# A change to a kernel

A Trainium2 kernel in Tile. Each change is traced through the code before it is run; then its result is given, and at the end why.

## The inputs

From the reference program:

~~~python
D_MODEL = 1024
BATCH = 1
SEQ = 256
DEPTH = 2
N_HYB = (DEPTH + 1) // 2
N_REC = DEPTH // 2
NORM_EPS = 1e-6
CONV_K = 4
D_FF = 2816
D_SSM = D_MODEL
SSM_HEAD_DIM = 64
SSM_HEADS = D_SSM // SSM_HEAD_DIM
SSM_GROUPS = 2
SSM_STATE = 128
SSM_CONV_DIM = D_SSM + 2 * SSM_GROUPS * SSM_STATE
SSD_CHUNK = 128
FOX_HEAD_DIM = 128
FOX_HEADS = 8
D_FOX = FOX_HEADS * FOX_HEAD_DIM
Q_BLOCK = 128
HYB_IN = D_SSM + SSM_CONV_DIM + SSM_HEADS + 3 * D_FOX + FOX_HEADS
D_RNN = D_MODEL
RNN_BLOCKS = 8
RNN_BLOCK = D_RNN // RNN_BLOCKS
RG_LRU_C = 8.0
kernel_name = "hybrid_ssd_fox_rglru_macaron_sandwich"
~~~

The reference program's inputs, by name, type and shape:

~~~text
x: float32 [1, 256, 1024]
norm_g: float32 [2, 6, 1024]
ffn_w_in: float32 [2, 2, 1024, 5632]
ffn_w_out: float32 [2, 2, 2816, 1024]
hyb_w_in: float32 [1, 1024, 5656]
ssm_conv_w: float32 [1, 4, 1536]
ssm_conv_b: float32 [1, 1536]
ssm_dt_bias: float32 [1, 16]
ssm_a_log: float32 [1, 16]
ssm_d: float32 [1, 16]
ssm_norm_g: float32 [1, 1024]
fox_b_f: float32 [1, 8]
hyb_w_out: float32 [1, 2048, 1024]
rec_w_in: float32 [1, 1024, 2048]
rec_conv_w: float32 [1, 4, 1024]
rec_conv_b: float32 [1, 1024]
rec_w_a: float32 [1, 8, 128, 128]
rec_b_a: float32 [1, 1024]
rec_w_x: float32 [1, 8, 128, 128]
rec_b_x: float32 [1, 1024]
rec_lambda: float32 [1, 1024]
rec_w_out: float32 [1, 1024, 1024]
~~~

## The kernel

This version passes the check below. Parts that the changes do not touch are left out, as marked.

~~~python
from contextlib import ExitStack
import concourse.bass as bass
import concourse.tile as tile
from concourse import mybir
from concourse.masks import make_causal_mask, make_identity, make_upper_triangular
from concourse._compat import with_exitstack
F32 = mybir.dt.float32
F32R = mybir.dt.float32r
BF16 = mybir.dt.bfloat16
AF = mybir.ActivationFunctionType
ALU = mybir.AluOpType
AX = mybir.AxisListType
PSUM = bass.MemoryType.PSUM
P = 128
NT = 2
DM = 1024
KT = DM // P
DFF = 2816
NF = DFF // P
HEADS = 16
FOX = 8
EPS = 1e-6
NEG = -1e30
SLAB = 1024
NA = 3
# ... lines 26 to 32 stand in the diff
    def out(f):
        plan.append(("O", ph, f, 0))
        if f < NF - DEFER:
            plan.append(("O", ph, f, 1))
        else:
            late.append(f)
    for f in range(NA, NF):
        plan.append(("B", ph, f))
        for _ in range(2 if len(pend) > 1 else 1):
            out(pend.pop(0))
        pend.append(f)
    plan.append(("O", ph, late.pop(0), 1))
    plan += [("O", ph, NF - 1, 0), ("END", ph, 0)]
    return plan + [("O", ph, f, 1) for f in late + [NF - 1]] + [("END", ph, 1)]
def out_plan(ph, n, defer):
    plan = []
    for k in range(n):
        plan.append(("O", ph, k, 0))
        if k < n - defer:
            plan.append(("O", ph, k, 1))
    plan.append(("END", ph, 0))
    return plan + [("O", ph, k, 1) for k in range(n - defer, n)] + [("END", ph, 1)]
# ... lines 55 to 62 stand in the diff
        plan += [("Q", ph, h), ("K", ph, h)]
    return plan + out_plan(ph, 16, DEFER - 1)
def rec_plan(ph):
    plan = [("RA", ph, c, t) for cs in ((0, 1, 2), (3,)) for t in range(NT) for c in cs]
    plan += [("GATE", ph, n) for n in range(8)]
    return plan + out_plan(ph, 8, DEFER - 1)
def slabs_of(op):
# ... lines 70 to 85 stand in the diff
    wp = ctx.enter_context(tc.tile_pool(name="wp", bufs=1))
    work = ctx.enter_context(tc.tile_pool(name="work", bufs=1))
# ... lines 88 to 94 stand in the diff
            n *= size
        clock[0] += n * (1 if rhs.dtype == F32R and n >= 256 else 4) / 2400.0
        pe.matmul(ps, lhsT=lhsT, rhs=rhs, start=start, stop=stop)
    def flip(ps, src):
# ... lines 99 to 106 stand in the diff
        item = [clock[0], gen]
        later.append(item)
        step(item)
    def catch_up():
        while later:
            item = min(later, key=lambda i: i[0])
            if item[0] > clock[0]:
                break
# ... lines 115 to 121 stand in the diff
        return psa.tile([P, 512], F32, name="side")
    xs = []
    for t in range(NT):
        xt = res.tile([P, DM], F32, name=f"x{t}")
        sp.dma_start(xt, x_in[t * P:(t + 1) * P, :])
        xs.append(xt)
    ident = const.tile([P, P], F32, name="ident")
    make_identity(nc, ident)
    plans = []
    for ph, what in enumerate(PHASES):
        plans.append({"ffn": ffn_plan, "hyb": hyb_plan, "rec": rec_plan}[what[0]](ph))
    order, where = [], {}
    for plan in plans:
        for op in plan:
            for key in slabs_of(op):
                if key not in where:
                    where[key] = len(order)
                    order.append(key)
    def slab_src(key):
        kind, ph = key[0], key[1]
        what = PHASES[ph]
        if kind == "I":
            return ffn_in[what[1], what[2], key[2], key[3]]
        if kind == "O":
            if what[0] == "ffn":
                return ffn_out[what[1], what[2], key[2]]
            return (hyb_out if what[0] == "hyb" else rec_out)[key[2]]
        if kind == "V":
            return hyb_v[key[2], key[3]]
        if kind == "RA":
# ... lines 152 to 169 stand in the diff
            late = is_late(key)
            if late and key[1] not in pools:
                break
# ... lines 173 to 195 stand in the diff
        dve.tensor_tensor(dst, ps[:, 0:256], tmp, op=ALU.add)
    def mm_wide(ps, steps):
        n = len(steps)
        for k, (sh, sl, mhl, mh) in enumerate(steps):
            wide = lambda: mm(ps, sh, mhl, k == 0, k == n - 1)
            if k < n - 1:
                wide()
            mm(ps[:, 0:256], sl, mh, False, False)
            if k == n - 1:
# ... lines 205 to 210 stand in the diff
    dve.memset(powers[:, 0:1], -0.5)
    dve.memset(powers[:, 1:2], 0.5)
    def rstd_of(dst, ms, weight):
        pool.tensor_scalar(dst, ms[:, 0:1], ms[:, 1:2], EPS / weight ** 2, op0=ALU.add, op1=ALU.add)
        pool.tensor_tensor(dst, dst, powers[:, 0:1], op=ALU.pow)
    state = {}
    def g_tile(l, j, name):
# ... lines 218 to 231 stand in the diff
            ms = mean_square([xt[:, 0:512], xt[:, 512:1024]], 1.0)
            r = work.tile([P, 1], F32, name="r", bufs=4)
            rstd_of(r, ms, 1.0)
# ... lines 235 to 243 stand in the diff
                flip(ps[:, k * P:(k + 1) * P], xn[h][:, k * P:(k + 1) * P])
            with tc.high_priority(offset=400):
# ... lines 246 to 251 stand in the diff
    def finish(ph, t, acc, weight):
        xt = xs[t]
# ... lines 254 to 268 stand in the diff
                if last:
                    sp.dma_start(out[t * P:(t + 1) * P, cols], xt[:, cols])
# ... lines 271 to 282 stand in the diff
            wc = slice(h * 512, (h + 1) * 512)
            i = 0
# ... lines 285 to 290 stand in the diff
        mm_wide(ps, [(w_[:, 0, c], w_[:, 1, c], xT[:, k, :, :], xT[:, k, 0, :]) for k, (w_, c) in enumerate(cols)])
        return ps
    def a_tile(xT, t, s):
        ps = rot()
        tt = slice(t * P, (t + 1) * P)
        steps = []
        for k in range(KT):
            c = slice((k % 4) * 256, (k % 4 + 1) * 256)
            w = s[k // 4]
            steps.append((xT[:, k, 0, tt], xT[:, k, 1, tt], w[:, :, c], w[:, 0, c]))
        mm_wide(ps, steps)
        return ps
    def run_ffn(ph, plan, xT, weight, hid):
        n_hid = DEFER + 2
        hidden, accs, made = {}, {}, set()
        def hidden_tile(f):
            if f not in hidden:
                hidden[f] = [hid.tile([P, NT * P], F32R, name="hid", bufs=2 * n_hid) for _ in range(2)]
            return hidden[f]
        def hidden_of(f, t, ps):
            if True:
                sg = hid.tile([P, 256], F32, name="sg", bufs=2)
                halves(sg, ps)
# ... lines 314 to 320 stand in the diff
                cols = slice(t * P, (t + 1) * P)
                split_to(ht[0][:, cols], ht[1][:, cols], pt[:, 0:P])
                made.add((f, t))
        for op in plan:
            kind = op[0]
            s = slabs(op)
            catch_up()
            if kind == "A":
                f, t = op[2], op[3]
                until(lambda: (ph, t) in normed)
                spawn(hidden_of(f, t, a_tile(xT, t, s)))
            elif kind == "B":
                f = op[2]
                pg, pu = (b_tile(xT, None, [(s[k // 4], slice((k % 4) * 256 + off, (k % 4) * 256 + off + P))
                                            for k in range(KT)]) for off in (0, P))
                sg = hid.tile([P, 256], F32, name="sg", bufs=2)
                up = hid.tile([P, 256], F32, name="up", bufs=2)
                halves(sg, pg)
                act.activation(sg, sg, func=AF.Silu)
                halves(up, pu)
                dve.tensor_tensor(up, sg, up, op=ALU.mult)
                ht = hidden_tile(f)
                split_to(ht[0], ht[1], up)
                made.update({(f, 0), (f, 1)})
            elif kind == "O":
                f, t = op[2], op[3]
                until(lambda: (f, t) in made)
                if t not in accs:
# ... lines 349 to 364 left out
    def softplus(dst, u, n, pool_):
# ... lines 366 to 375 left out
        dve.scalar_tensor_tensor(e, e, 1.0, z, op0=ALU.add, op1=ALU.mult)
        dve.tensor_scalar(s, u, 0.0, None, op0=ALU.max)
        dve.scalar_tensor_tensor(dst, e, 2.0, s, op0=ALU.mult, op1=ALU.add)
    def conv(src, wts, dst):
        act.activation(dst, src, func=AF.Identity, scale=wts[:, 3:4], bias=wts[:, 4:5])
        for j in (2, 1, 0):
            s = 3 - j
            dve.scalar_tensor_tensor(dst[:, s:256], src[:, 0:256 - s], wts[:, j:j + 1], dst[:, s:256],
                                     op0=ALU.mult, op1=ALU.add)
    def over(ap, n):
        return ap.unsqueeze(2).broadcast_to([P, ap.shape[1], n])
    def each(ap, n):
        return ap.unsqueeze(1).broadcast_to([P, n, ap.shape[1]])
    def run_out(ph, op, n, src, accs, parts, mp, slab):
# ... lines 390 to 395 stand in the diff
        if t not in accs:
            accs[t] = [side(), side()]
        out_step(accs[t], k, t, n, parts[k], slab)
    def run_hyb(ph, plan, xT, mp):
        y = mp.tile([P, 8, 256], F32, name="y")
        o = mp.tile([P, 8, 256], F32, name="o")
        dsk = mp.tile([P, 8], F32, name="dsk")
        act.dma_start(dsk, d_rep)
        gs = mp.tile([P, 8], F32, name="gs")
        act.dma_start(gs, ssm_g)
        cs = mp.tile([P, 64], F32, name="cs")
        dt = mp.tile([P, NT, 24], F32, name="dt")
        dec = mp.tile([P, HEADS], F32, name="dec")
        rows = tc.dram_tile([24, 256], F32, name="rows")
        at_pool = tc.tile_pool(name="at", bufs=1)
        at = at_pool.__enter__()
        v = [at.tile([P, DM], F32, name=f"v{t}") for t in range(NT)]
        sd_pool = tc.tile_pool(name="sd", bufs=1)
        sd = sd_pool.__enter__()
        xc = sd.tile([P, 8, 256], F32, name="xc")
# ... lines 416 to 431 stand in the diff
        csT = sd.tile([24, 256], F32, name="csT")
        cbm = sd.tile([P, 4, P], F32, name="cbm")
        btok = sd.tile([P, 2, P], F32, name="btok")
# ... lines 435 to 441 stand in the diff
            for t in range(NT):
                dve.scalar_tensor_tensor(d[:, t, 0:HEADS], dt[:, t, 0:HEADS], -1.0, am, op0=ALU.mult, op1=ALU.mult)
# ... lines 444 to 450 stand in the diff
            mm(ps[:, 24:48], ones, d0f, False, True)
            mm(ps[:, 48:64], ones, d[:, 0, 0:HEADS], True, True)
            dve.tensor_copy(cs, ps[:, 0:64])
            dve.tensor_tensor(dec, cs[:, 48:64], cs[:, 0:HEADS], op=ALU.subtract)
            act.activation(dec, dec, func=AF.Exp)
            pt = temp()
            mm(pt[0:24, 0:P], d[:, 0, :], upper, True, True)
            mm(pt[0:24, P:256], d[:, 1, :], upper, True, False)
            mm(pt[0:24, P:256], d0f, ones, False, True)
            dve.tensor_copy(csT, pt[0:24, 0:256])
# ... lines 461 to 467 stand in the diff
                    c = slice(t * P, (t + 1) * P)
                    j = 2 * t + g
                    mm(ps[:, j * P:(j + 1) * P], bc[:, g, c], bc[:, 2 + g, c], True, True)
            dve.tensor_tensor(cbm, ps.rearrange("p (j c) -> p j c", j=4), each(upper, 4), op=ALU.mult)
            pb = temp()
            for g in range(2):
                flip(pb[:, g * P:(g + 1) * P], bc[:, g, 0:P])
# ... lines 475 to 483 stand in the diff
                px = temp()
                for j in range(4):
                    flip(px[:, j * P:(j + 1) * P], xc[:, 4 * g + j, t * P:(t + 1) * P])
                X.append(sd.tile([P, 8, 64], F32, name=f"X{t}"))
# ... lines 488 to 494 stand in the diff
            act.copy(st, pst.rearrange("p (h c) -> p h c", h=8))
            for q in range(2):
                h0 = 8 * g + 4 * q
                ca = sd.tile([P, 4, 256], F32, name="ca")
                act.dma_start(ca, rows[h0:h0 + 4, :].rearrange("h t -> (h t)").unsqueeze(0).broadcast_to([P, 4 * 256]))
                gm = []
                for t in range(NT):
                    m = sd.tile([P, 4, P], F32, name="gm", bufs=2)
                    for j in range(4):
                        dve.tensor_scalar(m[:, j, :], ca[:, j, t * P:(t + 1) * P], cs[:, 24 * t + h0 + j:24 * t + h0 + j + 1], 0.0,
                                          op0=ALU.subtract, op1=ALU.min)
                    act.activation(m, m, func=AF.Exp)
                    dve.tensor_tensor(m, m, each(cbm[:, 2 * t + g, :], 4), op=ALU.mult)
                    gm.append(m)
# ... lines 509 to 519 stand in the diff
                        mm(py[r, 0:P], X[0][:, h, :], gm[0][:, j, :], True, True)
                        mm(py[r, P:256], X[1][:, h, :], gm[1][:, j, :], True, False)
                        mm(py[r, P:256], st[:, h, :], ce[:, j, :], False, True)
                    sk = at.tile([P, 256], F32, name="src", bufs=2)
                    dve.scalar_tensor_tensor(sk, xc[:, c, :], dsk[:, c:c + 1], py[:, 0:256], op0=ALU.mult, op1=ALU.add)
                    dve.tensor_tensor(y[:, c, :], y[:, c, :], sk, op=ALU.mult)
            done.add(("scan", g))
            tot = at.tile([P, 256], F32, name="src", bufs=2)
            for j in range(4):
                sq = tot if j == 0 else at.tile([P, 256], F32, name="th", bufs=2)
# ... lines 530 to 536 stand in the diff
            rr = at.tile([P, NT], F32, name="rr", bufs=2)
            dve.tensor_scalar(rr, ps[:, 0:NT], 1.0 / 512.0, 4.0 * EPS, op0=ALU.mult, op1=ALU.add)
            pool.tensor_tensor(rr, rr, powers[:, 0:1].broadcast_to([P, NT]), op=ALU.pow)
            dg = []
# ... lines 541 to 547 stand in the diff
            for j in range(4):
                c = 4 * g + j
                dve.scalar_tensor_tensor(y[:, c, :], y[:, c, :], gs[:, c:c + 1], pr[:, 0:256], op0=ALU.mult, op1=ALU.mult)
                done.add(("out", c))
            done.add(("ssd", g))
            if {("ssd", 0), ("ssd", 1)} <= done:
                sd_pool.__exit__(None, None, None)
        def fox(h):
            qT, kT = qk.pop(("Q", h)), qk.pop(("K", h))
            cumf = at.tile([P, 256], F32, name="cumf", bufs=2)
            act.dma_start(cumf, rows[HEADS + h:HEADS + h + 1, :].broadcast_to([P, 256]))
            m = at.tile([P, 3 * P], F32, name="m", bufs=2)
# ... lines 560 to 566 stand in the diff
            dve.scalar_tensor_tensor(m, ps[:, 0:3 * P], 128.0 ** -0.5, m, op0=ALU.mult, op1=ALU.add)
            mx, sm = at.tile([P, 2], F32, name="mx", bufs=2), at.tile([P, 2], F32, name="sm", bufs=2)
            spans = (slice(0, P), slice(P, 3 * P))
            for t, c in enumerate(spans):
                dve.tensor_reduce(mx[:, t:t + 1], m[:, c], axis=AX.X, op=ALU.max, negate=True)
                act.activation(m[:, c], m[:, c], func=AF.Exp, bias=mx[:, t:t + 1], accum_out=sm[:, t:t + 1])
# ... lines 573 to 585 stand in the diff
            mm(po[:, P:256], v[0][:, hc], pT[:, P:2 * P], True, False)
            mm(po[:, P:256], v[1][:, hc], pT[:, 2 * P:3 * P], False, True)
# ... lines 588 to 594 stand in the diff
        for op in plan:
            kind = op[0]
            s = slabs(op)
            catch_up()
# ... lines 599 to 636 stand in the diff
                k = op[2]
                until(lambda: ("out", k) in done)
                run_out(ph, op, 16, y[:, k, :] if k < 8 else o[:, k - 8, :], accs, parts, mp, s[0])
            else:
                finish(ph, op[2], accs[op[2]], 1.0)
    def run_rec(ph, plan, xT, mp):
        hs = mp.tile([P, 8, 256], F32, name="hs")
        gt = mp.tile([P, 8, 256], F32, name="gt")
# ... lines 645 to 650 left out
        act.dma_start(wx, rec_wx)
        hb = lr.tile([P, 8, 2], F32, name="hb")
        dve.tensor_scalar(hb, rv[:, :, 5:7], 0.5, None, op0=ALU.mult)
        lm, ls = lr.tile([P, 8], F32, name="lm"), lr.tile([P, 8], F32, name="ls")
        dve.tensor_scalar(lm, rv[:, :, 7], -1.0, None, op0=ALU.mult)
        softplus(ls, lm, 8, lr)
        dve.tensor_scalar(ls, ls, -4.0, None, op0=ALU.mult)
        xr = lr.tile([P, 8, 256], F32, name="xr")
# ... lines 659 to 666 stand in the diff
            act.copy(xr[:, 2 * c:2 * c + 2, t * P:(t + 1) * P], pt[:, 0:256].rearrange("p (j c) -> p j c", j=2))
            done.add(("x", c, t))
            if {("x", c, 0), ("x", c, 1)} <= done and c % 2:
                spawn(lru(2 * c - 2))
# ... lines 671 to 677 stand in the diff
            a = lr.tile([P, 4, 256], F32, name="a")
            b = lr.tile([P, 4, 256], F32, name="b")
            for j in range(4):
# ... lines 681 to 687 stand in the diff
                act.activation(r[:, j, :], pr[:, 0:256], func=AF.Tanh, scale=0.5, bias=hb[:, n, 0:1])
                act.activation(i[:, j, :], pi[:, 0:256], func=AF.Tanh, scale=0.5, bias=hb[:, n, 1:2])
                dve.tensor_scalar(r[:, j, :], r[:, j, :], 1.0, ls[:, n:n + 1], op0=ALU.add, op1=ALU.mult)
                dve.scalar_tensor_tensor(i[:, j, :], i[:, j, :], 1.0, c[:, j, :], op0=ALU.add, op1=ALU.mult)
            act.activation(a, r, func=AF.Exp)
            act.activation(r, r, func=AF.Tanh, scale=-1.0)
            act.activation(b, a, func=AF.Square)
            dve.scalar_tensor_tensor(b, b, 1.0, r, op0=ALU.add, op1=ALU.mult)
            act.activation(b, b, func=AF.Sqrt, scale=0.25)
            dve.tensor_tensor(b, b, i, op=ALU.mult)
            for j in range(4):
# ... lines 699 to 710 stand in the diff
        for op in plan:
            kind = op[0]
            s = slabs(op)
            catch_up()
# ... lines 715 to 724 stand in the diff
                until(lambda: ("out", k) in done)
                run_out(ph, op, 8, gt[:, k, :], accs, parts, mp, s[0])
            else:
                finish(ph, op[2], accs[op[2]], 1.0)
    def run(ph, xT):
        what = PHASES[ph]
        l, j = gsrc[ph]
        state["g_post"] = g_tile(l, j + 1, "g_post")
        if ph + 1 < len(PHASES):
            state["g_pre"] = g_tile(gsrc[ph + 1][0], gsrc[ph + 1][1], "g_pre")
        with ExitStack() as mine:
            mp = mine.enter_context(tc.tile_pool(name=f"ph{ph}", bufs=1))
            if what[0] == "ffn":
                pools[ph] = mp
# ... lines 739 to 743 left out
    for ph in range(len(PHASES)):
        xT = run(ph, xT)
_OUT = (256, 1024)
def _arrays(inp):
    import numpy as np
    a = {k: np.asarray(v) for k, v in inp.items()}
    c = np.ascontiguousarray
    L = a["ffn_w_in"].shape[0]
    w = a["ffn_w_in"].reshape(L, 2, 2, 4, P, 2, NF, P)
    ffn_in = c(w.transpose(0, 1, 6, 2, 4, 3, 5, 7)).reshape(L, 2, NF, 2, P, SLAB)
    ffn_out = a["ffn_w_out"].reshape(L, 2, NF, P, DM)
    hw = a["hyb_w_in"][0]
    def cols(m):
        n = m.shape[1] // P
        return c(m.reshape(KT, P, n, P).transpose(2, 1, 0, 3)).reshape(n, P, SLAB)
    def wide(m):
# ... lines 760 to 765 stand in the diff
        "x": a["x"].reshape(256, DM),
# ... lines 767 to 775 stand in the diff
        "d_rep": chan(np.repeat(a["ssm_d"][0], 64)[None], 8)[:, :, 0],
        "ssm_g": chan(a["ssm_norm_g"], 8)[:, :, 0],
        "hyb_out": a["hyb_w_out"][0].reshape(16, P, DM),
        "rec_a": wide(rw[:, 1024:]),
        "rec_cols": cols(rw[:, :1024]),
        "rec_vec": np.concatenate([chan(a["rec_conv_w"][0], 8)] + [chan(a[n], 8) for n in
                                  ("rec_conv_b", "rec_b_a", "rec_b_x", "rec_lambda")], axis=2),
        "rec_wa": a["rec_w_a"][0].transpose(1, 0, 2),
        "rec_wx": a["rec_w_x"][0].transpose(1, 0, 2),
        "rec_out": a["rec_w_out"][0].reshape(8, P, DM),
    }
def kernel(**inputs):
    import numpy as np
# ... lines 789 to 791 left out
    arrays, args = {}, []
    for name, a in _arrays(inputs).items():
        a = np.ascontiguousarray(a)
        arrays[f"in_{name}_dram"] = a
        args.append(nc.dram_tensor(f"in_{name}_dram", a.shape, mybir.dt.from_np(a.dtype), kind="ExternalInput").ap())
    args.append(nc.dram_tensor("out_0_dram", _OUT, F32, kind="ExternalOutput").ap())
# ... lines 798 to 801 left out
~~~

## The check

Each version is built for the chip and then run in the instruction-level simulator with its race detector on. The run must end, and the outputs must be finite and agree with the reference within bounds. A version can fail by a data race, a semaphore race, a deadlock, NaN or inf, wrong values, a read of memory that it has not written, or a refusal by the build. The simulator fills memory that was never written with NaN and refuses most reads of bytes that still belong to an earlier tile. Tile gives a tile its slot at its first write; tiles of one tag take their slots in the order in which the code first writes them, while other ready work may be reordered; a deadlock over slots is found when the kernel is built.

## Change 1, to the kernel above

~~~diff
--- before.py
+++ after.py
@@ -26,7 +26,7 @@
 DEFER = 7
 LATE = 5
 LOOKAHEAD = 6
-LAG_NORM, LAG_HID, LAG_RNN = 6.3, 2.6, 2.6
+MARGIN = 0.4
 def ffn_plan(ph):
     plan = [("A", ph, f, t) for t in range(NT) for f in range(NA)]
     pend, late = list(range(NA)), []
@@ -55,8 +55,8 @@
 def hyb_plan(ph):
     plan = []
     for t in range(NT):
-        plan += [("V", ph, c, t) for c in range(3)] + [("DTF", ph, t)]
-    plan += [("V", ph, 3, t) for t in range(NT)]
+        plan += [("V", ph, c, t) for c in range(3)]
+    plan += [("DTF", ph, 0)] + [("V", ph, 3, t) for t in range(NT)]
     plan += [("XBC", ph, c) for c in (8, 9, 10, 11, 0, 1, 2, 3, 4, 5, 6, 7)]
     plan += [("Z", ph, c) for c in range(8)]
     for h in range(FOX):
@@ -70,16 +70,40 @@
     kind, ph = op[0], op[1]
     if kind in ("A", "B", "V", "RA"):
         return [(kind if kind in ("V", "RA") else "I", ph, op[2], j) for j in range(2)]
-    if kind in ("XBC", "Z", "Q", "K", "GATE", "O"):
+    if kind in ("DTF", "XBC", "Z", "Q", "K", "GATE", "O"):
         return [(kind, ph, op[2])]
     return []
 PHASES = (("ffn", 0, 0), ("hyb", 0), ("ffn", 0, 1), ("ffn", 1, 0), ("rec", 0), ("ffn", 1, 1))
 @with_exitstack
 def hybrid_trunk(ctx: ExitStack, tc: tile.TileContext, x_in, norm_g, ffn_in, ffn_out,
-                 hyb_cols, hyb_v, hyb_dtf, conv_s, bias_dtf, a_log, d_rep, ssm_g, hyb_out,
+                 hyb_cols, hyb_v, conv_s, bias_dtf, a_log, d_rep, ssm_g, hyb_out,
                  rec_a, rec_cols, rec_vec, rec_wa, rec_wx, rec_out, out):
     nc = tc.nc
-    pe, act, dve, pool, sp = nc.tensor, nc.scalar, nc.vector, nc.gpsimd, nc.sync
+    pe, sp = nc.tensor, nc.sync
+    clock, later, ready_at = [0.0], [], [0.0]
+    class Timed:
+        def __init__(self, engine, rates):
+            self.engine, self.rates, self.at = engine, rates, 0.0
+        def __getattr__(self, name):
+            call = getattr(self.engine, name)
+            if name not in self.rates:
+                return call
+            def timed(dst, *args, **kw):
+                n = 1
+                for size in dst.shape[1:]:
+                    n *= size
+                fixed, per = self.rates[name]
+                self.at = max(self.at, clock[0], ready_at[0]) + fixed + per * n
+                if not kw.pop("aside", False):
+                    ready_at[0] = self.at + 0.1
+                return call(dst, *args, **kw)
+            return timed
+    act = Timed(nc.scalar, {"copy": (0.1, 0.00083), "activation": (0.2, 0.00083)})
+    dve = Timed(nc.vector, {"tensor_tensor": (0.07, 0.00104), "scalar_tensor_tensor": (0.13, 0.00104),
+                            "tensor_scalar": (0.13, 0.00052), "tensor_copy": (0.07, 0.00052),
+                            "tensor_reduce": (0.4, 0.0), "tensor_tensor_scan": (0.07, 0.00208), "reciprocal": (0.1, 0.006)})
+    pool = Timed(nc.gpsimd, {"tensor_tensor": (0.2, 0.17), "tensor_scalar": (0.2, 0.001),
+                             "scalar_tensor_tensor": (0.2, 0.002)})
     const = ctx.enter_context(tc.tile_pool(name="const", bufs=1))
     res = ctx.enter_context(tc.tile_pool(name="res", bufs=1))
     rawp = ctx.enter_context(tc.tile_pool(name="rawp", bufs=1))
@@ -88,7 +112,6 @@
     psr = ctx.enter_context(tc.tile_pool(name="psr", bufs=4, space=PSUM))
     psa = ctx.enter_context(tc.tile_pool(name="psa", bufs=4, space=PSUM))
     ctx.enter_context(tc.manual_schedule(engines={mybir.EngineType.PE}))
-    clock, later = [0.0], []
     def mm(ps, lhsT, rhs, start, stop):
         n = 1
         for size in rhs.shape[1:]:
@@ -99,8 +122,10 @@
         clock[0] += 0.11
         pe.transpose(ps, src, ident)
     def step(item):
+        ready_at[0] = clock[0] + 0.2
         try:
-            item[0] = clock[0] + next(item[1])
+            next(item[1])
+            item[0] = ready_at[0] + MARGIN
         except StopIteration:
             later.remove(item)
     def spawn(gen):
@@ -115,7 +140,9 @@
             step(item)
     def until(done):
         while not done():
-            step(min(later, key=lambda i: i[0]))
+            item = min(later, key=lambda i: i[0])
+            clock[0] = max(clock[0], item[0])
+            step(item)
     def rot():
         return psr.tile([P, 512], F32, name="rot")
     def side():
@@ -152,18 +179,19 @@
             return rec_a[key[2], key[3]]
         if kind == "GATE":
             return rec_cols[key[2]]
-        return hyb_cols[{"Z": 0, "XBC": 8, "Q": 20, "K": 28}[kind] + key[2]]
+        return hyb_cols[{"Z": 0, "XBC": 8, "Q": 20, "K": 28, "DTF": 36}[kind] + key[2]]
     def is_late(key):
         what = PHASES[key[1]][0]
         return key[0] == "O" and (what == "ffn" or key[2] >= {"hyb": 16, "rec": 8}[what] - LATE)
     split, ready = {}, [0]
     pools, held_pool = {}, []
-    hold = []
-    def behind(ins):
-        for h in hold:
+    hold, norms, splits = [], set(), []
+    def behind(ins, firsts):
+        for h in firsts:
             if h.ins.engine == ins.ins.engine:
                 tc.add_manual_dep(ins.ins, h.ins.name, mybir.DependencyInfo(
-                    mybir.DependencyClass.NoSync, mybir.DependencyReason.DATA), reason="split after the norms")
+                    mybir.DependencyClass.NoSync, mybir.DependencyReason.DATA), reason="norms and splits in turn")
+        return ins
     def prepare(n):
         while ready[0] < min(n, len(order)):
             key = order[ready[0]]
@@ -173,23 +201,19 @@
             ready[0] += 1
             raw = rawp.tile([P, SLAB], F32, name="raw", bufs=4)
             sp.dma_start(raw, slab_src(key))
-            n = 8 if not late else 7 if PHASES[key[1]][0] == "ffn" else LATE
-            w = (pools[key[1]] if late else wp).tile([P, 2, SLAB], F32R, name="w", bufs=n)
-            behind(act.copy(w[:, 0, :], raw))
-            behind(dve.tensor_tensor(w[:, 1, :], raw, w[:, 0, :].bitcast(F32), op=ALU.subtract))
+            slots = 8 if not late else 7 if PHASES[key[1]][0] == "ffn" else LATE
+            w = (pools[key[1]] if late else wp).tile([P, 2, SLAB], F32R, name="w", bufs=slots)
+            hi = behind(act.copy(w[:, 0, :], raw, aside=True), hold)
+            lo = behind(dve.tensor_tensor(w[:, 1, :], raw, w[:, 0, :].bitcast(F32), op=ALU.subtract, aside=True), hold)
+            splits[:] = [hi, lo]
             split[key] = w
     def slabs(op):
         keys = slabs_of(op)
         if keys:
-            prepare(max(where[k] for k in keys) + 1 + LOOKAHEAD)
+            if is_late(keys[0]):
+                until(lambda: op[1] in pools)
+            prepare(max(where[k] for k in keys) + 1 + (0 if norms else LOOKAHEAD))
         return [split[k] for k in keys]
-    def mm3(ps, pairs):
-        n = 3 * len(pairs)
-        i = 0
-        for lh, ll, rh, rl in pairs:
-            for a, b in ((lh, rh), (lh, rl), (ll, rh)):
-                mm(ps, a, b, i == 0, i == n - 1)
-                i += 1
     def halves(dst, ps):
         tmp = work.tile([P, 256], F32, name="half", bufs=2)
         act.copy(tmp, ps[:, 256:512])
@@ -205,6 +229,7 @@
                 wide()
             elif k == n // 2 - 1:
                 catch_up()
+        ready_at[0] = clock[0] + 0.2
     def split_to(hi, lo, src):
         return act.copy(hi, src), dve.tensor_tensor(lo, src, hi.bitcast(F32), op=ALU.subtract)
     powers = const.tile([P, 2], F32, name="powers")
@@ -218,14 +243,14 @@
         g = work.tile([P, DM], F32, name=name, bufs=1)
         sp.dma_start(g, norm_g[l, j:j + 1, :].broadcast_to([P, DM]))
         return g
-    def mean_square(src_halves, weight):
+    def mean_square(src_halves, weight, firsts=()):
         ms = work.tile([P, 2], F32, name="ms", bufs=4)
         for h, src in enumerate(src_halves):
             junk = work.tile([P, 512], BF16, name="junk", bufs=1)
-            act.activation(junk, src, func=AF.Square, scale=1.0 / (32.0 * weight), accum_out=ms[:, h:h + 1])
+            behind(act.activation(junk, src, func=AF.Square, scale=1.0 / (32.0 * weight), accum_out=ms[:, h:h + 1]), firsts)
         return ms
     normed = set()
-    def pre_norm(ph, t, xT, lag):
+    def pre_norm(ph, t, xT):
         xt = xs[t]
         xn = []
         with tc.high_priority(offset=400):
@@ -235,9 +260,9 @@
             for h in range(2):
                 cols = slice(h * 512, (h + 1) * 512)
                 xn.append(work.tile([P, 512], F32, name="xn", bufs=3))
-                held = dve.scalar_tensor_tensor(xn[h], xt[:, cols], r, state["g_pre"][:, cols], op0=ALU.mult, op1=ALU.mult)
-        hold[:] = [held]
-        yield lag
+                dve.scalar_tensor_tensor(xn[h], xt[:, cols], r, state["g_pre"][:, cols], op0=ALU.mult, op1=ALU.mult)
+        norms.add((ph, t))
+        yield
         for h in range(2):
             ps = rot()
             for k in range(4):
@@ -246,6 +271,7 @@
                 dst = [xT[:, 4 * h:4 * h + 4, j, t * P:(t + 1) * P] for j in range(2)]
                 held = split_to(dst[0], dst[1], ps.rearrange("p (k c) -> p k c", k=4))
         hold[:] = held
+        norms.discard((ph, t))
         normed.add((ph, t))
     def new_xT():
         return res.tile([P, KT, 2, NT * P], F32R, name="xT")
@@ -254,15 +280,17 @@
         last = ph == len(PHASES) - 1
         upto = [where[k] for op in (plans[ph + 1][:2 * NA] if not last else []) for k in slabs_of(op)]
         prepare(max(upto, default=0) + 1)
+        ready_at[0] = clock[0] + 0.2
         with tc.high_priority(offset=400):
-            ms = mean_square(acc, weight)
+            firsts = splits + hold
+            ms = mean_square(acc, weight, firsts)
             r = work.tile([P, 1], F32, name="r", bufs=4)
             rstd_of(r, ms, weight)
             hg = []
             for h in range(2):
                 cols = slice(h * 512, (h + 1) * 512)
                 hg.append(work.tile([P, 512], F32, name="xn", bufs=3))
-                dve.tensor_tensor(hg[h], acc[h], state["g_post"][:, cols], op=ALU.mult)
+                behind(dve.tensor_tensor(hg[h], acc[h], state["g_post"][:, cols], op=ALU.mult), firsts)
             for h in range(2):
                 cols = slice(h * 512, (h + 1) * 512)
                 dve.scalar_tensor_tensor(xt[:, cols], hg[h], r, xt[:, cols], op0=ALU.mult, op1=ALU.add)
@@ -271,12 +299,12 @@
         if not last:
             if t == 0:
                 state["xT_next"] = new_xT()
-            spawn(pre_norm(ph + 1, t, state["xT_next"], LAG_NORM))
+            spawn(pre_norm(ph + 1, t, state["xT_next"]))
     gsrc = [(0, 0), (0, 2), (0, 4), (1, 0), (1, 2), (1, 4)]
     state["g_pre"] = g_tile(0, 0, "g_pre")
     xT = new_xT()
     for t in range(NT):
-        spawn(pre_norm(0, t, xT, 0.0))
+        spawn(pre_norm(0, t, xT))
     def out_step(acc, k, t, n, act_hl, w):
         cols = slice(t * P, (t + 1) * P)
         for h in range(2):
@@ -285,6 +313,31 @@
             for a, b in ((0, 0), (0, 1), (1, 0)):
                 mm(acc[h], act_hl[a][:, cols], w[:, b, wc], k == 0 and i == 0, k == n - 1 and i == 2)
                 i += 1
+    def b_one(xT, w):
+        ps = rot()
+        n = 0
+        for k in range(KT):
+            c = slice(k * P, (k + 1) * P)
+            for a, b in ((0, 0), (0, 1), (1, 0)):
+                mm(ps[:, 0:256], w[:, a, c], xT[:, k, b, :], n == 0, n == 3 * KT - 1)
+                n += 1
+            if k == KT // 2 - 1:
+                catch_up()
+        ready_at[0] = clock[0] + 0.2
+        return ps[:, 0:256]
+    def a_one(xT, t, s):
+        ps = rot()
+        tt = slice(t * P, (t + 1) * P)
+        n = 0
+        for k in range(KT):
+            c = slice((k % 4) * 256, (k % 4 + 1) * 256)
+            for a, b in ((0, 0), (0, 1), (1, 0)):
+                mm(ps[:, 0:256], xT[:, k, a, tt], s[k // 4][:, b, c], n == 0, n == 3 * KT - 1)
+                n += 1
+            if k == KT // 2 - 1:
+                catch_up()
+        ready_at[0] = clock[0] + 0.2
+        return ps[:, 0:256]
     def b_tile(xT, w, cols=None):
         ps = rot()
         cols = cols or [(w, slice(k * P, (k + 1) * P)) for k in range(KT)]
@@ -314,7 +367,7 @@
                 h32 = hid.tile([P, 256], F32, name="h32", bufs=2)
                 act.activation(h32[:, 0:P], sg[:, 0:P], func=AF.Silu)
                 dve.tensor_tensor(h32[:, P:256], h32[:, 0:P], sg[:, P:256], op=ALU.mult)
-                yield LAG_HID
+                yield
                 pt = rot()
                 flip(pt[:, 0:P], h32[:, P:256])
                 ht = hidden_tile(f)
@@ -390,6 +443,7 @@
         k, t = op[2], op[3]
         if k not in parts:
             keep = k >= n - DEFER + 1
+            until(lambda: not keep or ph in pools)
             parts[k] = [(pools[ph] if keep else mp).tile([P, 256], F32R, name="os", bufs=2 * DEFER - 2 if keep else 4)
                         for _ in range(2)]
             split_to(parts[k][0], parts[k][1], src)
@@ -416,16 +470,11 @@
         bc = sd.tile([P, 4, 256], F32, name="bc")
         cw = sd.tile([P, 12, 5], F32, name="cw")
         act.dma_start(cw, conv_s)
-        dve.tensor_scalar(cw, cw, 0.5, None, op0=ALU.mult)
         bias = sd.tile([P, 24], F32, name="bias")
         act.dma_start(bias, bias_dtf.broadcast_to([P, 24]))
         am = sd.tile([P, HEADS], F32, name="am")
         act.dma_start(am, a_log.broadcast_to([P, HEADS]))
         act.activation(am, am, func=AF.Exp)
-        wd = sd.tile([P, KT, 24], F32, name="wd")
-        act.dma_start(wd, hyb_dtf)
-        wdh, wdl = sd.tile([P, KT, 24], F32R, name="wdh"), sd.tile([P, KT, 24], F32R, name="wdl")
-        split_to(wdh, wdl, wd)
         u = sd.tile([P, NT, 24], F32, name="u")
         d = sd.tile([P, NT, 24], F32, name="d")
         d0f = sd.tile([P, 24], F32, name="d0f")
@@ -435,7 +484,15 @@
         accs, parts, qk, done = {}, {}, {}, set()
         def temp():
             return rot() if accs else side()
-        def gates():
+        def gates(praw):
+            ut = sd.tile([24, 256], F32, name="ut")
+            dve.tensor_copy(ut, praw[0:24, :])
+            yield
+            pu = temp()
+            for t in range(NT):
+                clock[0] += 0.11
+                pe.transpose(pu[:, 24 * t:24 * t + 24], ut[:, t * P:(t + 1) * P], ident[0:24, 0:24])
+            dve.tensor_tensor(u, pu[:, 0:48].rearrange("p (t c) -> p t c", t=NT), each(bias, NT), op=ALU.add)
             fcol = slice(HEADS, HEADS + FOX)
             dve.tensor_scalar(u[:, :, fcol], u[:, :, fcol], -1.0, None, op0=ALU.mult)
             softplus(dt.rearrange("p t c -> p (t c)"), u.rearrange("p t c -> p (t c)"), NT * 24, sd)
@@ -444,7 +501,7 @@
             dve.tensor_scalar(d[:, :, fcol], dt[:, :, fcol], -1.0, None, op0=ALU.mult)
             dve.memset(d0f[:, 0:HEADS], 0.0)
             dve.tensor_copy(d0f[:, fcol], d[:, 0, fcol])
-            yield 6.0
+            yield
             ps = temp()
             mm(ps[:, 0:24], upper, d[:, 0, :], True, True)
             mm(ps[:, 24:48], upper, d[:, 1, :], True, False)
@@ -461,7 +518,7 @@
             act.dma_start(rows, csT)
             done.add("gates")
         def weights_cb():
-            yield 4.0
+            yield
             ps = temp()
             for t in range(NT):
                 for g in range(2):
@@ -475,9 +532,9 @@
             act.copy(btok, pb[:, 0:256].rearrange("p (g c) -> p g c", g=2))
             done.add("cb")
         def ssd(g):
-            yield 4.0
+            yield
             while not {"gates", "cb", ("scan", g - 1)} <= done | {("scan", -1)}:
-                yield 0.5
+                yield
             hs = slice(8 * g, 8 * g + 8)
             X = []
             for t in range(NT):
@@ -488,7 +545,7 @@
                 dve.tensor_tensor(X[t], px.rearrange("p (h c) -> p h c", h=8), over(dt[:, t, hs], 64), op=ALU.mult)
             dX = sd.tile([P, 8, 64], F32, name="dX")
             dve.tensor_tensor(dX, X[0], over(dec[:, hs], 64), op=ALU.mult)
-            yield 2.6
+            yield
             pst = temp()
             mm(pst, btok[:, g, :], dX.rearrange("p h c -> p (h c)"), True, True)
             st = sd.tile([P, 8, 64], F32, name="dX")
@@ -509,11 +566,11 @@
                 ce = ca[:, :, P:256]
                 act.activation(ce, ce, func=AF.Exp)
                 dve.tensor_tensor(ce, ce, each(bc[:, 2 + g, P:256], 4), op=ALU.mult)
-                yield 6.0
+                yield
                 for jj in range(2):
                     c = 4 * g + 2 * q + jj
                     while ("z", c) not in done:
-                        yield 0.5
+                        yield
                     py = temp()
                     for k in range(2):
                         h, j, r = 4 * q + 2 * jj + k, 2 * jj + k, slice(64 * k, 64 * k + 64)
@@ -530,7 +587,7 @@
                 act.activation(sq, y[:, 4 * g + j, :], func=AF.Square)
                 if j:
                     dve.tensor_tensor(tot, tot, sq, op=ALU.add)
-            yield 3.5
+            yield
             ps = temp()
             for t in range(NT):
                 mm(ps[:, t:t + 1], tot[:, t * P:(t + 1) * P], ones[:, 0:1], True, True)
@@ -541,7 +598,7 @@
             for t in range(NT):
                 dg.append(at.tile([P, P], F32, name="dg", bufs=2))
                 dve.tensor_scalar(dg[t], ident, rr[:, t:t + 1], None, op0=ALU.mult)
-            yield 2.0
+            yield
             pr = temp()
             for t in range(NT):
                 mm(pr[:, t * P:(t + 1) * P], ones, dg[t], True, True)
@@ -560,7 +617,7 @@
             c0, c1 = HEADS + h, 24 + HEADS + h
             dve.scalar_tensor_tensor(m[:, 0:P], mask3[:, 0:P], cs[:, c0:c0 + 1], cumf[:, 0:P], op0=ALU.add, op1=ALU.subtract)
             dve.scalar_tensor_tensor(m[:, P:3 * P], mask3[:, P:3 * P], cs[:, c1:c1 + 1], cumf, op0=ALU.add, op1=ALU.subtract)
-            yield 1.5
+            yield
             ps = temp()
             mm(ps[:, 0:P], qT[:, 0:P], kT[:, 0:P], True, True)
             mm(ps[:, P:3 * P], qT[:, P:256], kT, True, True)
@@ -573,13 +630,13 @@
             dve.reciprocal(sm, sm)
             for t, c in enumerate(spans):
                 dve.tensor_scalar(m[:, c], m[:, c], sm[:, t:t + 1], None, op0=ALU.mult)
-            yield 4.0
+            yield
             pt = temp()
             for j in range(3):
                 flip(pt[:, j * P:(j + 1) * P], m[:, j * P:(j + 1) * P])
             pT = at.tile([P, 3 * P], F32, name="pT", bufs=2)
             act.copy(pT, pt[:, 0:3 * P])
-            yield 1.0
+            yield
             hc = slice(h * P, (h + 1) * P)
             po = temp()
             mm(po[:, 0:P], v[0][:, hc], pT[:, 0:P], True, True)
@@ -588,7 +645,8 @@
             act.copy(o[:, h, :], po[:, 0:256])
             done.add(("out", 8 + h))
             if h == FOX - 1:
-                until(lambda: {("ssd", 0), ("ssd", 1)} <= done)
+                while not {("ssd", 0), ("ssd", 1)} <= done:
+                    yield
                 at_pool.__exit__(None, None, None)
                 held_pool.append(tc.tile_pool(name=f"late{ph}", bufs=1))
                 pools[ph] = held_pool[0].__enter__()
@@ -599,38 +657,28 @@
             if kind == "V":
                 c, t = op[2], op[3]
                 until(lambda: (ph, t) in normed)
-                halves(v[t][:, c * 256:(c + 1) * 256], a_tile(xT, t, s))
+                act.copy(v[t][:, c * 256:(c + 1) * 256], a_one(xT, t, s))
             elif kind == "DTF":
-                t = op[2]
-                tt = slice(t * P, (t + 1) * P)
-                ps = rot()
-                mm3(ps[:, 0:24], [(xT[:, k, 0, tt], xT[:, k, 1, tt], wdh[:, k, :], wdl[:, k, :]) for k in range(KT)])
-                dve.tensor_tensor(u[:, t, :], ps[:, 0:24], bias, op=ALU.add)
-                if t == NT - 1:
-                    spawn(gates())
+                spawn(gates(b_one(xT, s[0])))
             elif kind == "XBC":
                 c = op[2]
-                src = at.tile([P, 256], F32, name="src", bufs=2)
-                halves(src, b_tile(xT, s[0]))
                 h = at.tile([P, 256], F32, name="hc", bufs=2)
-                th = at.tile([P, 256], F32, name="th", bufs=2)
-                conv(src, cw[:, c, :], h)
-                act.activation(th, h, func=AF.Tanh)
-                dve.scalar_tensor_tensor(xc[:, c, :] if c < 8 else bc[:, c - 8, :], th, 1.0, h, op0=ALU.add, op1=ALU.mult)
+                conv(b_one(xT, s[0]), cw[:, c, :], h)
+                act.activation(xc[:, c, :] if c < 8 else bc[:, c - 8, :], h, func=AF.Silu)
                 if c == 11:
                     spawn(weights_cb())
                 elif c in (3, 7):
                     spawn(ssd(c // 4))
             elif kind == "Z":
                 c = op[2]
-                halves(y[:, c, :], b_tile(xT, s[0]))
+                zp = b_one(xT, s[0])
                 th = at.tile([P, 256], F32, name="th", bufs=2)
-                act.activation(th, y[:, c, :], func=AF.Tanh, scale=0.5)
-                dve.scalar_tensor_tensor(y[:, c, :], th, 1.0, y[:, c, :], op0=ALU.add, op1=ALU.mult)
+                act.activation(th, zp, func=AF.Tanh, scale=0.5)
+                dve.scalar_tensor_tensor(y[:, c, :], th, 1.0, zp, op0=ALU.add, op1=ALU.mult)
                 done.add(("z", c))
             elif kind in ("Q", "K"):
                 qk[(kind, op[2])] = at.tile([P, 256], F32, name="qk", bufs=4)
-                halves(qk[(kind, op[2])], b_tile(xT, s[0]))
+                act.copy(qk[(kind, op[2])], b_one(xT, s[0]))
                 if kind == "K":
                     spawn(fox(op[2]))
             elif kind == "O":
@@ -659,8 +707,8 @@
         accs, parts, done = {}, {}, set()
         def turn(c, t, ps):
             xa = lr.tile([P, 256], F32, name="xa", bufs=2)
-            halves(xa, ps)
-            yield 1.3
+            act.copy(xa, ps)
+            yield
             pt = rot()
             for j in range(2):
                 flip(pt[:, j * P:(j + 1) * P], xa[:, j * P:(j + 1) * P])
@@ -671,7 +719,7 @@
         def lru(n0):
             nn = slice(n0, n0 + 4)
             while n0 and "scan" not in done:
-                yield 0.5
+                yield
             c = lr.tile([P, 4, 256], F32, name="c")
             r = lr.tile([P, 4, 256], F32, name="r")
             i = lr.tile([P, 4, 256], F32, name="i")
@@ -681,7 +729,7 @@
                 conv(xr[:, n0 + j, :], rv[:, n0 + j, :], c[:, j, :])
             for j in range(4):
                 n = n0 + j
-                yield LAG_RNN
+                yield
                 pr, pi = side(), side()
                 mm(pr[:, 0:256], wa[:, n, :], c[:, j, :], True, True)
                 mm(pi[:, 0:256], wx[:, n, :], c[:, j, :], True, True)
@@ -699,12 +747,13 @@
                 dve.tensor_tensor_scan(hs[:, n0 + j, :], a[:, j, :], b[:, j, :], 0.0, op0=ALU.mult, op1=ALU.add)
             done.add("scan")
             while ("gate", n0 + 3) not in done:
-                yield 0.5
+                yield
             act.activation(gt[:, nn, :], gt[:, nn, :], func=AF.Gelu_apprx_tanh)
             dve.tensor_tensor(gt[:, nn, :], gt[:, nn, :], hs[:, nn, :], op=ALU.mult)
             done.update(("out", n) for n in range(n0, n0 + 4))
             if n0 == 4:
-                until(lambda: ("out", 0) in done)
+                while ("out", 0) not in done:
+                    yield
                 lr_pool.__exit__(None, None, None)
                 held_pool.append(tc.tile_pool(name=f"late{ph}", bufs=1))
                 pools[ph] = held_pool[0].__enter__()
@@ -715,10 +764,10 @@
             if kind == "RA":
                 c, t = op[2], op[3]
                 until(lambda: (ph, t) in normed)
-                spawn(turn(c, t, a_tile(xT, t, s)))
+                spawn(turn(c, t, a_one(xT, t, s)))
             elif kind == "GATE":
                 n = op[2]
-                halves(gt[:, n, :], b_tile(xT, s[0]))
+                act.copy(gt[:, n, :], b_one(xT, s[0]))
                 done.add(("gate", n))
             elif kind == "O":
                 k = op[2]
@@ -760,6 +809,7 @@
         n = m.shape[1] // 256
         return c(m.reshape(2, 4, P, n, 256).transpose(3, 0, 2, 1, 4)).reshape(n, 2, P, SLAB)
     z, xbc, dt, q, k, v, f = np.split(hw, np.cumsum([1024, 1536, 16, 1024, 1024, 1024]), axis=1)
+    dtf = np.concatenate([dt, f, np.zeros((DM, P - 24), np.float32)], axis=1)
     rw = a["rec_w_in"][0]
     chan = lambda m, n: m.reshape(-1, n, P).transpose(2, 1, 0)
     return {
@@ -767,9 +817,8 @@
         "norm_g": a["norm_g"],
         "ffn_in": ffn_in,
         "ffn_out": ffn_out,
-        "hyb_cols": np.concatenate([cols(z), cols(xbc), cols(q), cols(k)]),
+        "hyb_cols": np.concatenate([cols(z), cols(xbc), cols(q), cols(k), cols(dtf)]),
         "hyb_v": wide(v),
-        "hyb_dtf": np.concatenate([dt, f], axis=1).reshape(KT, P, 24).transpose(1, 0, 2),
         "conv_s": np.concatenate([chan(a["ssm_conv_w"][0], 12), chan(a["ssm_conv_b"][0][None], 12)], axis=2),
         "bias_dtf": np.concatenate([a["ssm_dt_bias"], a["fox_b_f"]], axis=1),
         "a_log": a["ssm_a_log"],
~~~

### Trace

1. The hunks in order.
- Constants: the fixed lags become `MARGIN`.
- `hyb_plan`: one `DTF` op at index 0, placed before the `V` column 3 ops. `slabs_of` gives it a slab.
- Signature and `Timed`: act, dve and pool are wrapped, and each timed call advances `self.at` and, unless `aside` is set, `ready_at`.
- `step`, `until`: resume times come from `ready_at[0] + MARGIN`, and `until` advances the clock.
- `prepare`, `slabs`, `behind`: NoSync edges, `norms` cuts the lookahead, and late keys wait for `pools`.
- `finish`, `mean_square`, `pre_norm`: norms are queued behind the last splits.
- `b_one`, `a_one`: 24 matmuls of 256 columns into one `rot` tile.
- `run_out`: waits for `pools` when `keep`.
- Hybrid phase: `cw` is not halved, `wd`/`wdh`/`wdl` go, `ut` enters, and V, XBC, Z, Q and K read PSUM directly.
- fox and lru: inner `until` calls become yields.
- Recurrent phase: `turn`, `GATE` and `RA` use the one-pass forms.
- Host: `cols(dtf)` is appended as column 36.

2. Wrapper. Every timed call shown passes its destination first. `kw.pop("aside", False)` runs before `return call(dst, *args, **kw)`, so the engine never sees that keyword. `memset` and `dma_start` are not in the rates and pass through. `clock`, `later` and `ready_at` are set before `Timed` is used. This closes.

3. Projection arithmetic. The products (0,0), (0,1), (1,0) give hi·hi + hi·lo + lo·hi, with start at n == 0 and stop at n == 23. A `catch_up()` halfway may trace other groups on the PE, but they use other tiles, and two live tiles never share a bank. Closed by `ps = rot()`.

4. DTF. The host pads 16 + 8 columns to 128, and column 36 follows 8 + 12 + 8 + 8. The output holds channels on partitions 0–23. `ut` [24, 256] is written by `dve.tensor_copy(ut, praw[0:24, :])` in the step that `spawn` runs at once. Each transpose takes [24, 128] with a 24×24 identity to [128, 24]. `u` is then written whole from `pu[:, 0:48]` plus bias, before `softplus` reads it. Legal and initialised.

5. XBC. Previously half-scaled h gave (tanh h + 1)·h, which is silu(2h). Now the unscaled h goes through `Silu`, the same value. `conv` reads `src` from PSUM; its vector op has one PSUM tensor and `dst` in SBUF. The Trainium skill's PSUM page says a second PSUM tensor input would read as zeros; here there is only one. Z likewise reads `zp` from PSUM with `th` in SBUF. Values hold.

6. Edges of `behind`. Could a norm wait on a split whose slot depends on that norm? At an END, `wp` holds the six slabs of the next phase, plus k = 10 (hybrid) or k = 2 (recurrent), still needed by the deferred t = 1 product. That is 7 of 8 slots, so the last split does not need a later reader. Closed by `bufs=slots` with 8.

7. Pool exits. fox(7) closes `at` while earlier foxes might live. Stage ends are chained through monotone `self.at` values, and stage k of fox(6) precedes stage k of fox(7), so the lower index finishes first. Both `ssd` flags are awaited by a yield loop. This closes.

8. PSUM `side` slots in the recurrent phase. `psa` has 4 slots. `accs[t] = [side(), side()]` takes two per t, and they stay until `finish`. `pr, pi = side(), side()` in `lru` takes two more on every j step, regardless of `accs` (the hybrid's `temp()` switches to `rot`; lru does not). Question: are all four j steps of lru(4) traced before ("O", 0, t=1) writes the second pair?

9. Clock of lru(0), with T0 its start. With idle engines, `turn(1,1)` would resume halfway through RA (2,1). The first step traces four convs; each costs an activation 0.41 + 0.1 and three vector ops of about 0.40 + 0.1, so about 2.0. The item lands at about T0 + 0.2 + 8 + 0.4 = T0 + 8.6. One j step costs two F32 matmuls (0.85 together), two activations (1.02) and two vector ops (0.86), plus the 0.4 margin: about 3.1. The four steps therefore run no earlier than about 8.6, 11.7, 14.9 and 18.0, later with the coarse `catch_up` points. `done.add("scan")` comes at T0 + 18 to 21.

10. Clock of lru(4). Its second line is `while n0 and "scan" not in done:`, so it starts no earlier than T0 + 18. Its own four convs add 8.6 even on idle engines, so the first j step is not before T0 + 26.6, and the last not before T0 + 36. In fact `self.at` of act and dve already carries the tail of lru(0) (Exp, Tanh, Square, Sqrt and four scans, about 10, plus the remaining part of the step), which moves the first j step to about T0 + 40.

11. Clock of the plan. From T0: half of RA (2,1) 1.28, two RA at 2.56, eight GATE at 2.56, three turns at 0.22 and lru(0)'s matmuls 3.4. This reaches ("O", 0, t=0) at about T0 + 31. ("out", 0) is set already: lru(0) needs the scan and gate 3, both done by about T0 + 21, so `until(lambda: ("out", k) in done)` does not drive lru(4). Slab 0 is not late (late begins at k = 3), so `slabs` does not wait for `pools` either.

12. Following it through. O(0,0) takes two `side` slots, and O(0,1) takes the other two at about T0 + 32, before lru(4)'s last j step on the most favourable estimate and before its first on the fuller one. At k = 2, `keep` is true (8 − 6 = 2), and `until(lambda: not keep or ph in pools)` forces lru(4) through its remaining j steps. Their `pr` and `pi` are first written after all four accumulators.

13. Does a slot come free? The accumulators are released only after `finish` reads them, which needs the matmuls for k = 2 to 7. PE is under `manual_schedule`, so those stand behind the `pr` matmul in PE order. The `pr` matmul waits for an accumulator's release, and the release waits for matmuls behind `pr`: a cycle. The lines removed gave lags of `LAG_RNN` = 2.6 and 0.5, about 10.4 per lru, so both lrus cleared their `side` tiles before the first O.

14. Remaining places. Putting yields for the inner `until` calls in fox and lru is not at fault in itself: `step` sets each polled item 0.6 past the clock, so others get their turn. `sd` loses 2304 bytes per partition and gains 1024, so space does not grow.

15. Weighing. Values, initialisation and operand legality close. The one fault is the four `psa` slots all being held by `accs` in the recurrent phase while lru(4) still needs `side()`. The margin of the estimate is several microseconds even with idle engines. The forecast is a slot deadlock found when the kernel is built.

Verdict before the run: it deadlocks (chance of passing: 9 in 100).

### Result

The version deadlocked.

~~~text
DeadlockException: Deadlock detected!
Tile g_post_4429 (needed by I-4430, InstDMACopy from kernel.py::244) is waiting for a slot of tag 'g_post' (without tag= or offset=, a tile's tag is its name) of pool 'work' (bufs=1); all of that tag's slots are held by g_post_1937.
Tile g_pre_4431 (needed by I-4432, InstDMACopy from kernel.py::244) is waiting for a slot of tag 'g_pre' (without tag= or offset=, a tile's tag is its name) of pool 'work' (bufs=1); all of that tag's slots are held by g_pre_1939.
Tile cumf_3526 (needed by I-3527, InstDMACopy from kernel.py::615) is waiting for a slot of tag 'cumf' (without tag= or offset=, a tile's tag is its name) of pool 'at' (bufs=2); all of that tag's slots are held by cumf_3315, cumf_3384.
Tile m_3317 (needed by I-3318, InstTensorScalarPtr from kernel.py::99) is waiting for a slot of tag 'm' (without tag= or offset=, a tile's tag is its name) of pool 'at' (bufs=2); all of that tag's slots are held by m_3179, m_3248.
Tile ca_3746 (needed by I-3747, InstDMACopy from kernel.py::556) is waiting for a slot of tag 'ca' (without tag= or offset=, a tile's tag is its name) of pool 'sd' (bufs=1); all of that tag's slots are held by ca_3146.
Tile qk_3256 (needed by I-3282, InstTensorCopy from kernel.py::99) is waiting for a slot of tag 'qk' (without tag= or offset=, a tile's tag is its name) of pool 'at' (bufs=4); all of that tag's slots are held by qk_3080, qk_3112, qk_3187, qk_3219.
Tile rot_3395 (needed by I-3396, InstMatmult from kernel.py::120) is waiting for a slot of tag 'rot' (without tag= or offset=, a tile's tag is its name) of pool 'psr' (bufs=4); all of that tag's slots are held by rot_3257, rot_3289, rot_3326, rot_3358.
Tile w_3533 (needed by I-3534, InstTensorCopy from kernel.py::99) is waiting for a slot of tag 'w' (without tag= or offset=, a tile's tag is its name) of pool 'wp' (bufs=8); all of that tag's slots are held by w_3184, w_3216, w_3253, w_3285, w_3322, w_3354, w_3391, w_3423.
[cut]
~~~

## Trying a fix

The printed part of the message, which is cut, shows `rot_3395` waiting while four projections hold `rot`, and `qk_3256`, which is Q of head 2, waiting for Q and K of heads 0 and 1. Resume times now follow the estimated Vector and Scalar backlog, so Q and K of heads 0 to 3 and Q of head 4 are traced before `fox(0)` reads `qT` and `kT`. That read stands behind `rot_3395` in PE order, yet it must free `qk`. `m_3317` likewise needs the transposes of `fox(0)`. The timed `yield` in `fox` in place of 1.5 set this off. A repair must bound the live heads by data, not by clock: two, as `m` and `pT` have two slots. The `side()` pair in `lru` (steps 8 to 13) is the same slip and is mended too.

~~~diff
--- before.py
+++ after.py
@@ -678,4 +678,5 @@
                 done.add(("z", c))
             elif kind in ("Q", "K"):
+                until(lambda: op[2] < 2 or ("out", 6 + op[2]) in done)
                 qk[(kind, op[2])] = at.tile([P, 256], F32, name="qk", bufs=4)
                 act.copy(qk[(kind, op[2])], b_one(xT, s[0]))
@@ -731,5 +732,5 @@
                 n = n0 + j
                 yield
-                pr, pi = side(), side()
+                pr, pi = (rot(), rot()) if accs else (side(), side())
                 mm(pr[:, 0:256], wa[:, n, :], c[:, j, :], True, True)
                 mm(pi[:, 0:256], wx[:, n, :], c[:, j, :], True, True)
~~~

Head h is projected only after `fox(h - 2)` has been traced to its end, so at most two heads hold the four `qk`, two `m` and two `pT` slots, and every release stands earlier in PE order. In the recurrent phase the gate products take `rot` once `accs` holds `side`. The remaining risk is a later phase that this deadlock hid, such as `xa` with two slots under a backlog, or an order edge between norms and splits. Chance of passing: 76 in 100.

The patched version passed the check.

The run confirms that the patched version passes; it was not run on a chip. The `until` line cures the fault for the check. It waits for all of `fox(h - 2)`, giving up the overlap of the next projections with its last stages. The `qk` slots are free of their readers once the score matmuls of that head are traced, so this orders more than the printed cycle needs. "A repair must bound the live heads by data, not by clock: two" is too strict: the fixed lag of 1.5 was a bound by clock and passed, and the cycle in the message closes only at Q of head 4. More `bufs` for `qk` is another place, not run; `rot` cannot simply be given more, as `psr` and `psa` already take all eight PSUM banks. The `lru` hunk was not tested alone and is not proven.

## Why change 1 failed

The deciding rule comes from the message, from `bufs=4` and from `manual_schedule`: PE keeps the order in which its instructions are traced, so every PE instruction that the release of a slot waits for must be traced before the PE instruction that needs the slot.

Before the change, the fixed lag of 1.5 kept the score matmuls close behind their projections. The wake time now carries the modelled ACT and DVE backlog in `self.at`. The ssd stage that wrote `ca`, just before fox(0), likely fed that backlog; the lag was not recounted.

On a chip. The build stops while the instructions are being ordered, so no program exists and nothing reaches a chip.

The trace in hindsight. The outcome was reached by a wrong cause. Step 15 decided it and is false: "The one fault is the four `psa` slots". The message names, as far as it is printed, no `psa` tile. Step 7 followed fox only for pool exits and never counted how far projections run ahead of the scores.

The sums of steps 9 to 11 recount correctly from the printed rates. Whether the recurrent cycle they suggest would have followed is open: the patched version takes `rot` there once `accs` is set, and the only build with modelled ready times and without that line had already deadlocked in the hybrid phase.

To carry over. When fixed resume delays of traced stages become modelled ready times and PE order is fixed by hand, count for every tag how many producers can be traced before the consumer that frees the first slot, in each phase.
